# Neighbourhood attention: the high/low split of the keys handled in two column halves across ScalarE and VectorE, with matching semaphore counts

A Trainium2 kernel in raw Bass, reviewed for correctness before it was run.

## The reference

~~~python
import math
import jax
import jax.numpy as jnp
from jax import lax
import numpy as np
D_MODEL = 1024
BATCH = 1
SEQ = 1024
DEPTH = 1
GRID_W = 64
CTX_LEN = 256
EPS = 1e-6
HY_WIDTH = D_MODEL // 2
HY_ORDER = 2
SHORT_CONV = 3
FILT_BANDS = 8
FILT_EMB = 1 + 2 * FILT_BANDS
FILT_HIDDEN = 64
DECAY_TARGET = 1e-2
FAST_DECAY_PCT = 0.3
SLOW_DECAY_PCT = 1.5
NA_HEADS = 8
NA_HEAD_DIM = 64
NA_WIDTH = NA_HEADS * NA_HEAD_DIM
NA_WIN_H = 8
NA_WIN_W = 16
NA_COL_BLOCK = 16
NA_COL_BAND = 32
N_EXPERTS = 16
EC_CAPACITY = 2
D_FF_EXPERT = 2816
COL_Q = 3 * HY_WIDTH
COL_K = COL_Q + NA_WIDTH
COL_V = COL_K + NA_WIDTH
COL_G_HY = COL_V + NA_WIDTH
COL_G_NA = COL_G_HY + D_MODEL
P_IN = COL_G_NA + D_MODEL
kernel_name = 'hybrid_hyena_natten_ec_dit_block'
def _rmsnorm(x, g):
    x32 = x.astype(jnp.float32)
    y = x32 * lax.rsqrt(jnp.mean(x32 * x32, axis=-1, keepdims=True) + EPS)
    return y.astype(x.dtype) * g
def _modulate(h, shift, scale):
    return h * (1.0 + scale) + shift
def _heads(t):
    return t.reshape(t.shape[0], t.shape[1], NA_HEADS, NA_HEAD_DIM)
def _short_conv(u, w, b):
    L = u.shape[1]
    pad = SHORT_CONV // 2
    up = jnp.pad(u, ((0, 0), (pad, pad), (0, 0)))
    y = b
    for j in range(SHORT_CONV):
        y = y + up[:, j:j + L] * w[j]
    return y
def _hyena_filters(L, w1, b1, w2, b2, w3, freq):
    pos = jnp.arange(L, dtype=jnp.float32)
    t = pos / max(L - 1, 1)
    omega = 2.0 * math.pi * pos / L
    bands = jnp.linspace(1e-4, FILT_BANDS - 1, FILT_BANDS, dtype=jnp.float32)
    ang = omega[:, None] * bands[None, :]
    feats = jnp.concatenate([t[:, None], jnp.cos(ang), -jnp.sin(ang)], axis=-1)
    h = jnp.sin(freq * (feats @ w1 + b1))
    h = jnp.sin(freq * (h @ w2 + b2))
    h = (h @ w3).astype(jnp.float32).reshape(L, 2, HY_ORDER, HY_WIDTH)
    max_decay = math.log(DECAY_TARGET) / FAST_DECAY_PCT
    min_decay = math.log(DECAY_TARGET) / SLOW_DECAY_PCT
    deltas = jnp.linspace(min_decay, max_decay, HY_WIDTH, dtype=jnp.float32)
    decay = jnp.exp(-t[:, None] * jnp.abs(deltas)[None, :])
    return h * decay[:, None, None, :]
def _bidir_long_conv(u, h_past, h_future, skip):
    L = u.shape[1]
    k = jnp.concatenate([h_past, jnp.zeros_like(h_past[:1]), h_future[:0:-1]], axis=0)
    u32 = u.astype(jnp.float32)
    U = jnp.fft.rfft(u32, n=2 * L, axis=1)
    K = jnp.fft.rfft(k, axis=0)
    y = jnp.fft.irfft(U * K[None], n=2 * L, axis=1)[:, :L]
    return (y + u32 * skip.astype(jnp.float32)).astype(u.dtype)
def _hyena_mixer(z, short_w, short_b, skip, w1, b1, w2, b2, w3, freq):
    u = _short_conv(z, short_w, short_b)
    v, x1, x2 = jnp.split(u, 3, axis=-1)
    filt = _hyena_filters(z.shape[1], w1, b1, w2, b2, w3, freq)
    y = x1 * _bidir_long_conv(v, filt[:, 0, 0], filt[:, 1, 0], skip[0])
    y = x2 * _bidir_long_conv(y, filt[:, 0, 1], filt[:, 1, 1], skip[1])
    return y
def _na_latent(q, k, v, kc, vc, rpb):
    B, L = q.shape[0], q.shape[1]
    rows = L // GRID_W
    kh = min(NA_WIN_H, rows)
    n_cb = GRID_W // NA_COL_BLOCK
    n_loc = kh * NA_COL_BAND
    scale = NA_HEAD_DIM ** -0.5
    qg = q.reshape(B, rows, GRID_W, NA_HEADS, NA_HEAD_DIM)
    kg = k.reshape(B, rows, GRID_W, NA_HEADS, NA_HEAD_DIM)
    vg = v.reshape(B, rows, GRID_W, NA_HEADS, NA_HEAD_DIM)
    q_cols = np.arange(GRID_W).reshape(n_cb, NA_COL_BLOCK)
    band_start = np.clip(q_cols[:, 0] - NA_WIN_W // 2, 0, GRID_W - NA_COL_BAND)
    band_cols = band_start[:, None] + np.arange(NA_COL_BAND)[None, :]
    win_start = np.clip(q_cols - NA_WIN_W // 2, 0, GRID_W - NA_WIN_W)
    kcol = band_cols[:, None, :]
    in_win = (kcol >= win_start[:, :, None]) & (kcol < win_start[:, :, None] + NA_WIN_W)
    ci = np.clip(kcol - q_cols[:, :, None] + NA_WIN_W - 1, 0, 2 * NA_WIN_W - 2)
    def row_block(r):
        rs = jnp.clip(r - NA_WIN_H // 2, 0, rows - kh)
        q_r = lax.dynamic_index_in_dim(qg, r, axis=1, keepdims=False)
        q_r = q_r.reshape(B, n_cb, NA_COL_BLOCK, NA_HEADS, NA_HEAD_DIM)
        k_band = lax.dynamic_slice_in_dim(kg, rs, kh, axis=1)[:, :, band_cols]
        v_band = lax.dynamic_slice_in_dim(vg, rs, kh, axis=1)[:, :, band_cols]
        s_loc = jnp.einsum('bnqhd,bknchd->bhnqkc', q_r, k_band).astype(jnp.float32) * scale
        ri = rs + jnp.arange(kh) - r + NA_WIN_H - 1
        bias = rpb[:, ri[None, None, :, None], ci[:, :, None, :]].astype(jnp.float32)
        s_loc = jnp.where(in_win[:, :, None, :], s_loc + bias, -jnp.inf)
        s_ctx = jnp.einsum('bnqhd,bmhd->bhnqm', q_r, kc).astype(jnp.float32) * scale
        s = jnp.concatenate([s_loc.reshape(B, NA_HEADS, n_cb, NA_COL_BLOCK, n_loc), s_ctx], axis=-1)
        p = jax.nn.softmax(s, axis=-1).astype(v.dtype)
        p_loc = p[..., :n_loc].reshape(B, NA_HEADS, n_cb, NA_COL_BLOCK, kh, NA_COL_BAND)
        o = (jnp.einsum('bhnqkc,bknchd->bnqhd', p_loc, v_band)
             + jnp.einsum('bhnqm,bmhd->bnqhd', p[..., n_loc:], vc))
        return o.reshape(B, GRID_W, NA_WIDTH)
    out = lax.map(row_block, jnp.arange(rows))
    return out.transpose(1, 0, 2, 3).reshape(B, L, NA_WIDTH)
def _ctx_attention(q, k, v):
    B, M = q.shape[0], q.shape[1]
    s = jnp.einsum('bqhd,bkhd->bhqk', q, k).astype(jnp.float32) * (NA_HEAD_DIM ** -0.5)
    p = jax.nn.softmax(s, axis=-1).astype(v.dtype)
    return jnp.einsum('bhqk,bkhd->bqhd', p, v).reshape(B, M, NA_WIDTH)
def _merge(z, hy_out, na_out, w_branch_hy, w_branch_na, w_out):
    a = hy_out @ w_branch_hy
    b = na_out @ w_branch_na
    g_hy = jax.nn.sigmoid(z[..., COL_G_HY:COL_G_NA])
    g_na = jax.nn.sigmoid(z[..., COL_G_NA:P_IN])
    return (g_hy * a + g_na * b) @ w_out
def _ec_ffn(h, w_router, w_gate, w_up, w_down):
    B, L, _ = h.shape
    cap = EC_CAPACITY * L // N_EXPERTS
    aff = jax.nn.softmax((h @ w_router).astype(jnp.float32), axis=-1)
    g, idx = lax.top_k(jnp.swapaxes(aff, 1, 2), cap)
    g_e, idx_e = jnp.swapaxes(g, 0, 1), jnp.swapaxes(idx, 0, 1)
    b_ix = jnp.arange(B)[None, :, None]
    x_e = h[b_ix, idx_e]
    def expert(args):
        xe, wg, wu, wd = args
        return (jax.nn.silu(xe @ wg) * (xe @ wu)) @ wd
    y_e = lax.map(expert, (x_e, w_gate, w_up, w_down))
    return jnp.zeros_like(h).at[b_ix, idx_e].add(g_e[..., None].astype(h.dtype) * y_e)
def setup_inputs(seed: int = 0) -> dict:
    key = jax.random.key(seed)
    ks = jax.random.split(key, 28)
    def nrm(k, shape, s):
        return jax.random.normal(k, shape, jnp.float32) * s
    return {
        'x': nrm(ks[0], (BATCH, SEQ, D_MODEL), 1.0),
        'c': nrm(ks[1], (BATCH, D_MODEL), 1.0),
        'ctx': nrm(ks[2], (BATCH, CTX_LEN, D_MODEL), 1.0),
        'c_ctx': nrm(ks[3], (D_MODEL,), 1.0),
        'w_mod': nrm(ks[4], (DEPTH, D_MODEL, 6 * D_MODEL), 0.2 * D_MODEL ** -0.5),
        'b_mod': nrm(ks[5], (DEPTH, 6 * D_MODEL), 0.01),
        'norm1_g': 1.0 + nrm(ks[6], (DEPTH, D_MODEL), 0.05),
        'norm2_g': 1.0 + nrm(ks[7], (DEPTH, D_MODEL), 0.05),
        'w_in': nrm(ks[8], (DEPTH, D_MODEL, P_IN), D_MODEL ** -0.5),
        'b_in': nrm(ks[9], (DEPTH, P_IN), 0.01),
        'hy_short_w': nrm(ks[10], (DEPTH, SHORT_CONV, 3 * HY_WIDTH), 0.5),
        'hy_short_b': nrm(ks[11], (DEPTH, 3 * HY_WIDTH), 0.01),
        'hy_skip': nrm(ks[12], (DEPTH, HY_ORDER, HY_WIDTH), 0.5),
        'filt_w1': nrm(ks[13], (DEPTH, FILT_EMB, FILT_HIDDEN), FILT_EMB ** -0.5),
        'filt_b1': nrm(ks[14], (DEPTH, FILT_HIDDEN), 0.1),
        'filt_w2': nrm(ks[15], (DEPTH, FILT_HIDDEN, FILT_HIDDEN), FILT_HIDDEN ** -0.5),
        'filt_b2': nrm(ks[16], (DEPTH, FILT_HIDDEN), 0.1),
        'filt_w3': nrm(ks[17], (DEPTH, FILT_HIDDEN, 2 * HY_ORDER * HY_WIDTH), 0.005),
        'filt_freq': 1.0 + nrm(ks[18], (DEPTH, FILT_HIDDEN), 0.1),
        'na_rpb': nrm(ks[19], (DEPTH, NA_HEADS, 2 * NA_WIN_H - 1, 2 * NA_WIN_W - 1), 0.1),
        'w_branch_hy': nrm(ks[20], (DEPTH, HY_WIDTH, D_MODEL), HY_WIDTH ** -0.5),
        'w_branch_na': nrm(ks[21], (DEPTH, NA_WIDTH, D_MODEL), NA_WIDTH ** -0.5),
        'w_out': nrm(ks[22], (DEPTH, D_MODEL, D_MODEL), D_MODEL ** -0.5),
        'w_router': nrm(ks[23], (DEPTH, D_MODEL, N_EXPERTS), D_MODEL ** -0.5),
        'w_gate': nrm(ks[24], (DEPTH, N_EXPERTS, D_MODEL, D_FF_EXPERT), D_MODEL ** -0.5),
        'w_up': nrm(ks[25], (DEPTH, N_EXPERTS, D_MODEL, D_FF_EXPERT), D_MODEL ** -0.5),
        'w_down': nrm(ks[26], (DEPTH, N_EXPERTS, D_FF_EXPERT, D_MODEL), D_FF_EXPERT ** -0.5),
        'final_g': 1.0 + nrm(ks[27], (D_MODEL,), 0.05),
    }
def reference(x, c, ctx, c_ctx, w_mod, b_mod, norm1_g, norm2_g, w_in, b_in, hy_short_w, hy_short_b,
              hy_skip, filt_w1, filt_b1, filt_w2, filt_b2, filt_w3, filt_freq, na_rpb, w_branch_hy,
              w_branch_na, w_out, w_router, w_gate, w_up, w_down, final_g):
    for i in range(DEPTH):
        last = i == DEPTH - 1
        hy_params = (hy_short_w[i], hy_short_b[i], hy_skip[i], filt_w1[i], filt_b1[i],
                     filt_w2[i], filt_b2[i], filt_w3[i], filt_freq[i])
        mod_x = jax.nn.silu(c) @ w_mod[i] + b_mod[i]
        mod_c = jax.nn.silu(c_ctx) @ w_mod[i] + b_mod[i]
        sh1, sc1, g1, sh2, sc2, g2 = jnp.split(mod_x[:, None, :], 6, axis=-1)
        csh1, csc1, cg1, csh2, csc2, cg2 = jnp.split(mod_c, 6)
        hx = _modulate(_rmsnorm(x, norm1_g[i]), sh1, sc1)
        hc = _modulate(_rmsnorm(ctx, norm1_g[i]), csh1, csc1)
        zx = hx @ w_in[i] + b_in[i]
        if last:
            kvc = hc @ w_in[i][:, COL_K:COL_G_HY] + b_in[i][COL_K:COL_G_HY]
            kc, vc = (_heads(t) for t in jnp.split(kvc, 2, axis=-1))
        else:
            zc = hc @ w_in[i] + b_in[i]
            kc, vc = _heads(zc[..., COL_K:COL_V]), _heads(zc[..., COL_V:COL_G_HY])
        hy_x = _hyena_mixer(zx[..., :COL_Q], *hy_params)
        na_x = _na_latent(_heads(zx[..., COL_Q:COL_K]), _heads(zx[..., COL_K:COL_V]),
                          _heads(zx[..., COL_V:COL_G_HY]), kc, vc, na_rpb[i])
        mix_x = _merge(zx, hy_x, na_x, w_branch_hy[i], w_branch_na[i], w_out[i])
        if not last:
            hy_c = _hyena_mixer(zc[..., :COL_Q], *hy_params)
            na_c = _ctx_attention(_heads(zc[..., COL_Q:COL_K]), kc, vc)
            mix_c = _merge(zc, hy_c, na_c, w_branch_hy[i], w_branch_na[i], w_out[i])
            ctx = ctx + cg1 * mix_c
            hc2 = _modulate(_rmsnorm(ctx, norm2_g[i]), csh2, csc2)
            ctx = ctx + cg2 * _ec_ffn(hc2, w_router[i], w_gate[i], w_up[i], w_down[i])
        x = x + g1 * mix_x
        hx2 = _modulate(_rmsnorm(x, norm2_g[i]), sh2, sc2)
        x = x + g2 * _ec_ffn(hx2, w_router[i], w_gate[i], w_up[i], w_down[i])
    return _rmsnorm(x, final_g)
_drawn_inputs = setup_inputs
def setup_inputs(seed=0):
    import zlib
    import numpy as np
    out = dict(_drawn_inputs(seed))
    spreads = {}
    factors = {'ctx': 200.0,
     'c_ctx': 200.0,
     'b_mod': 8.0,
     'norm1_g': 8.0,
     'norm2_g': 200.0,
     'w_in': 3.343,
     'b_in': 57.308,
     'hy_short_w': 3.199,
     'hy_short_b': 200.0,
     'hy_skip': 4.681,
     'filt_w1': 5.504,
     'filt_b1': 8.0,
     'filt_w2': 4.722,
     'filt_b2': 8.0,
     'filt_w3': 5.602,
     'filt_freq': 8.0,
     'na_rpb': 64.0,
     'w_branch_hy': 4.155,
     'w_branch_na': 200.0,
     'w_out': 3.47,
     'w_router': 8.0,
     'w_gate': 8.0,
     'w_up': 8.0,
     'w_down': 8.0}
    for name, (base, spread) in spreads.items():
        noise = np.random.default_rng([zlib.crc32(name.encode()), seed]).standard_normal(out[name].shape)
        drawn = base * np.exp(spread * noise) if base else spread * noise
        out[name] = jnp.asarray(drawn.astype(out[name].dtype))
    for name, factor in factors.items():
        out[name] = (out[name] * factor).astype(out[name].dtype)
    return out
~~~

## The kernel before

This version passed the check below.

Parts that the change does not touch are left out, as marked.

~~~python
import math
from contextlib import ExitStack
import numpy as np
import concourse.bass as bass
from concourse import mybir
F32 = mybir.dt.float32
F32R = mybir.dt.float32r
U32 = mybir.dt.uint32
ALU = mybir.AluOpType
ACT = mybir.ActivationFunctionType
AX_X = mybir.AxisListType.X
P = 128
T = 1024
D = 1024
CTX = 256
W = T + CTX
KD = D // P
TT = T // P
NT = W // P
EPS = 1e-6
HY = 512
HEADS, HD = 8, 64
GRID_W = 64
ROWS = T // GRID_W
WIN_H, WIN_W = 8, 16
E_N, CAP, FF = 16, 128, 2816
FC = 64
FEMB = 17
P_IN = 5 * D
NEG = -1.0e30
C_NORM1, C_BIN, C_SW, C_SB, C_SKIP, N_PAR = 0, 8, 48, 84, 96, 104
TWO_PI_HI = 6.28125
TWO_PI_LO = 2.0 * math.pi - TWO_PI_HI
ROUND = 1.5 * 2.0 ** 23
MOD_CHUNKS = 6 * D // 512
MOD_EARLY = 2 * D // 512
UNIT = 256
CH_UNIT = UNIT // P
class Tally:
# ... lines 40 to 44 left out
    def wait(self, but=0):
        self.eng.wait_ge(self.sem, self.turn + self.done - but)
    def then_wait(self, ins):
        self.inc(ins)
# ... lines 49 to 55 left out
class Maker:
    def __init__(self, nc, ctx, phase=""):
        self.nc, self.ctx, self.phase = nc, ctx, phase
    def sb(self, name, shape, dt=F32, side="left"):
        return self.ctx.enter_context(self.nc.sbuf_tensor(self.phase + name, shape, dt, side=side))
    def psum(self, name, shape):
        return self.ctx.enter_context(self.nc.psum_tensor(self.phase + name, shape, F32))
    def sem(self, name):
        return self.ctx.enter_context(self.nc.semaphore(name))
# ... lines 65 to 71 left out
def modulate_and_norm(nc, sems, a, keep):
    h_hi, h_lo, par, ident, c_silu = keep["h_hi"], keep["h_lo"], keep["par"], keep["ident"], keep["c_silu"]
    NC = MOD_EARLY
    with ExitStack() as ctx:
# ... lines 76 to 110 left out
        with nc.Block() as block:
            @block.sync
            def _(sp):
# ... lines 114 to 122 left out
                for dst, name in ((feats[:], "feats"), (w1[:], "filt_w1"), (w2[:], "filt_w2"),
                                  (mlp_col[:, 0:3], "filt_cols")):
                    sp.dma_start(dst, a[name]).then_inc(mlp_in, 16)
                w_src = a["w_mod"].rearrange("(p k) (n c) -> n p k c", k=KD, c=512)
                x_src, ctx_src = (a[n].rearrange("(t p) d -> p t d", p=P) for n in ("x", "ctx"))
# ... lines 128 to 142 left out
            def _(pe):
                pe.wait_ge(rows_in, 6 * 16)
                pe.transpose(ps_col[:, 0:N_PAR], par_rows[:], ident[0:N_PAR, 0:N_PAR]).then_inc(par_done, 1)
                def mlp(w, src):
                    for th in range(2):
                        pe.matmul(ps_x[0:FC, th, :], w, src[:, th * 512:(th + 1) * 512], start=True, stop=True
# ... lines 149 to 207 left out
            def _(dve):
# ... lines 209 to 255 left out
                for n, (k, g) in enumerate(fills):
# ... lines 257 to 259 left out
                    dve.tensor_tensor(h_lo[:, k, cols], h_full[:, n % 2, 0:nt * P], h_hi[:, k, cols].bitcast(F32),
                                      ALU.subtract).then_inc(lo_done, 1)
SEG_HY, SEG_Q, SEG_K, SEG_V, SEG_G = (0, 6), (6, 2), (8, 2), (10, 2), (12, 8)
N_UNITS = P_IN // UNIT
def project(nc, sems, a, keep, v_tok):
    h_hi, h_lo, par = keep["h_hi"], keep["h_lo"], keep["par"]
    with ExitStack() as ctx:
# ... lines 267 to 287 left out
        with nc.Block() as block:
            @block.sync
            def _(sp):
# ... lines 291 to 294 left out
                def load(u, s):
                    sp.wait_ge(lo_ready, u + 1)
                    sp.dma_start(w_raw[:, s], src[u]).then_inc(w_in[s], 16)
                def store_conv(u):
                    for c in range(CH_UNIT):
                        sp.wait_ge(conv_ready, CH_UNIT * u + c + 3)
                        sp.dma_start(u_d[CH_UNIT * u + c], conv[:, c, :]).then_inc(stored[c], 16)
                def store_stage(n, dst, c0, cols):
                    for c in range(CH_UNIT):
                        sp.wait_ge(evacuated, n + (5 if cols == W else 2 * c + 2) + 8)
                        sp.dma_start(dst[c0 + c, :, 0:cols], stage[:, c, 0:cols]).then_inc(stored[c], 16)
                sp.sem_inc(stored[0], 16)
                sp.sem_inc(stored[1], 16)
# ... lines 308 to 330 left out
            def _(pe):
# ... lines 332 to 368 left out
                for s in range(2):
                    begin(SEG_V[0] + s)
                    for tp in range(NT // 2):
                        n = n_v + 5 * s + tp
                        pe.wait_ge(evacuated, n + 1)
                        for t in range(2):
                            o = ps[:, n % 8, t * UNIT:(t + 1) * UNIT]
                            tok = slice((2 * tp + t) * P, (2 * tp + t + 1) * P)
                            pe.matmul(o, ones[:], bv_row[:, s * UNIT:(s + 1) * UNIT], start=True, stop=False)
                            for k in range(KD):
# ... lines 379 to 387 left out
            def _(act):
                act.sem_inc(evacuated, 8)
                def split(s, i, before):
                    act.wait_ge(w_in[s], 16 * i + 16)
                    if before is not None:
                        act.wait_ge(z_done, before + 4)
                    act.activation(w_hi[:, s], w_raw[:, s], ACT.Copy).then_inc(hi_ready, 1)
                def evacuate(n, bank, out, func, bias, scale=1.0):
                    act.wait_ge(z_done, n + 5)
                    act.activation(out, ps[:, bank, :], func, bias=bias, scale=scale).then_inc(evacuated, 1)
                def own_bias(c, ch, count):
                    act.activation(bias[:, c:c + 1], par[:, bass.ds(C_BIN + ch, 1)], ACT.Copy).then_inc(bias_ready, 1)
                    act.wait_ge(bias_ready, count)
                    return bias[:, c:c + 1]
# ... lines 402 to 437 left out
                for s in range(2):
                    split(1 - s, (SEG_V[0] + s + 1) // 2, n_v + 5 * s)
                    for tp in range(NT // 2):
                        n = n_v + 5 * s + tp
                        act.wait_ge(z_done, n + 5)
                        act.activation(v_tok[:, 2 * tp:2 * tp + 2, s * UNIT:(s + 1) * UNIT],
                                       ps[:, n % 8, :].rearrange("p (t c) -> p t c", t=2), ACT.Copy
                                       ).then_inc(evacuated, 1)
                def gates(i, s, last=False):
# ... lines 447 to 461 left out
            def _(dve):
# ... lines 463 to 471 left out
                def split(u, s):
                    dve.wait_ge(hi_ready, u + 1)
                    dve.tensor_tensor(w_lo[:, s], w_raw[:, s], w_hi[:, s].bitcast(F32), ALU.subtract
                                      ).then_inc(lo_ready, 1)
                split(0, 0)
# ... lines 477 to 503 left out
T_ROWS = 14
T_MIN = -6
HALF = P // 2
CTX0 = 5 * P
def attend(nc, sems, a, keep, v_tok, na_t):
    ident = keep["ident"]
    with ExitStack() as ctx:
        m = Maker(nc, ctx, "attn_")
        q_raw = m.sb("q_raw", [P, 2, T])
        k_raw = m.sb("k_raw", [P, 2, W])
        q_two = m.sb("q_two", [P, 2, T], F32R)
        k_hi, k_lo = m.sb("k_hi", [P, 2, W], F32R), m.sb("k_lo", [P, 2, W], F32R)
        t_raw = m.sb("t_raw", [P, 2, T_ROWS, GRID_W])
        table = m.sb("table", [P, 2, T_ROWS, GRID_W])
# ... lines 518 to 528 left out
        qk_in, t_in = ([sems(f"{n}{s}") for s in range(2)] for n in ("qk_in", "t_in"))
        mask_in = sems("mask_in")
        q_high, k_high, q_split, k_split, tables, scored, max_ready, exps, turned = (
            sems(n) for n in ("q_high", "k_high", "q_split", "k_split", "tables", "scored", "max_ready", "exps", "turned"))
        copied, filled, used, step, zeros = (
            sems(n) for n in ("probs_copied", "filled", "used", "c_dve_step", "zeros"))
        PAIRS, UNITS = HEADS // 2, 2 * TT
        FILLS = UNITS + TT
        def f_unit(n):
            return n + max(n - TT - 2, 0)
        def f_turn(i):
            return min(UNITS, i + TT + 3) + i
        def blocks(i):
            r0, n = key_rows(i)
            out = [(b, r0 // 2 + b) for b in range(n // 2)]
            if n % 2:
                out.append((4, r0 // 2 + 4))
            return out
        with nc.Block() as block:
            @block.sync
            def _(sp):
                qk = a["qk_d"].rearrange("(w g p) t -> w g p t", w=2, p=HD)
                sp.dma_start(mask[:], a["na_mask"]).then_inc(mask_in, 16)
                rpb = a["rpb"]
                for g in range(HEADS):
                    hh = g % 2
                    if g >= 2:
                        sp.wait_ge(k_split, g - 1)
                        sp.wait_ge(q_split, g - 1)
                    for half in range(2):
                        rows = slice(half * HALF, (half + 1) * HALF)
                        sp.dma_start(q_raw[rows, hh], qk[0, g][:, 0:T]).then_inc(qk_in[hh], 16)
                        sp.dma_start(k_raw[rows, hh], qk[1, g]).then_inc(qk_in[hh], 16)
                    if g >= 2:
                        sp.wait_ge(tables, g - 1)
                    for half in range(2):
                        src = bass.AP(rpb.tensor, (g * 15 + 1 - half) * P + 1, [[1, GRID_W], [P, T_ROWS], [1, GRID_W]])
                        sp.dma_start(t_raw[half * HALF:(half + 1) * HALF, hh], src).then_inc(t_in[hh], 16)
                for dst, name in ((keep["h2"][0:FC, :], "hidden_d"), (keep["w3"][0:FC, :], "filt_w3"),
                                  (keep["dft"][:], "dft"), (keep["idft"][:], "idft")):
                    sp.dma_start(dst, a[name]).then_inc(keep["hyena_in"], 16)
                sp.wait_ge(qk_in[0], 64 * PAIRS)
                sp.wait_ge(t_in[0], 32 * PAIRS)
                sp.sem_inc(qk_in[0], 64)
                sp.sem_inc(t_in[0], 32)
            @block.tensor
            def _(pe):
                pe.sem_inc(scored, 1)
                pe.sem_inc(turned, 2)
                pe.sem_inc(filled, 2)
                def turn_probs(j, n):
                    pe.wait_ge(exps, UNITS * j + n + 3)
                    pe.wait_ge(copied, UNITS * j + n + 1)
                    for b, _ in blocks(n % TT) + [(5, 0), (6, 0)]:
                        mm = pe.transpose(ps_t[:, b // 4, (b % 4) * P:(b % 4 + 1) * P],
                                          prob[:, n % 2, b * P:(b + 1) * P], ident[:])
                    mm.then_inc(turned, 1)
                def scores(j, s):
                    i, hh = s % TT, s // TT
                    r0, rows = key_rows(i)
                    if i == 0:
                        pe.wait_ge(k_split, 2 * j + hh + 1)
                        pe.wait_ge(q_split, 2 * j + hh + 1)
                    cols = [(0, r0 * GRID_W, 512), (512, T, CTX)]
                    if rows > WIN_H:
                        cols = [(0, r0 * GRID_W, 512), (512, r0 * GRID_W + 512, GRID_W), (576, T, CTX)]
                    pe.wait_ge(exps, UNITS * j + s + 1)
                    for o, c, w in cols:
                        for x, k in enumerate((k_hi, k_lo)):
                            mm = pe.matmul(ps_s[:, s % 2, o:o + w], q_two[:, hh, i * P:(i + 1) * P],
                                           k[:, hh, c:c + w], start=(x == 0), stop=(x == 1))
                    mm.then_inc(scored, 1)
                def head_cols(tile, j, hh):
                    at = j * P + hh * HD
                    return v_tok[:, tile, at:at + HD] if isinstance(at, int) else v_tok[:, tile, bass.ds(at, HD)]
                def product(j, n):
                    pe.wait_ge(copied, UNITS * j + n + 2)
                    f = f_unit(n)
                    pe.wait_ge(used, FILLS * j + f + 1)
                    todo = blocks(n % TT) + [(5, TT), (6, TT + 1)]
                    for x, (b, tile) in enumerate(todo):
                        mm = pe.matmul(ps_o[:, f % 2, 0:HD], prob_t[:, n % 2, b, :],
                                       head_cols(tile, j, n // TT),
                                       start=(x == 0), stop=(x == len(todo) - 1))
                    mm.then_inc(filled, 1)
                def turn_out(j, i):
                    f = f_turn(i)
                    pe.wait_ge(used, FILLS * j + max(f_unit(TT + i) + 3, f + 1))
                    pe.transpose(ps_o[:, f % 2, 0:P], na[:, i, :], ident[:]).then_inc(filled, 1)
                def at_step(j, s, now, before):
                    if s >= 2 and now:
                        turn_probs(j, s - 2)
                    elif s < 2 and before:
                        turn_probs(j - 1, UNITS + s - 2)
                    if now:
                        scores(j, s)
                    if s == 3 and before:
                        turn_out(j - 1, TT - 2)
                        turn_out(j - 1, TT - 1)
                    if s >= 3 and now:
                        product(j, s - 3)
                    elif s < 3 and before:
                        product(j - 1, UNITS + s - 3)
                        turn_out(j - 1, TT + s - 5)
                    if s >= TT + 5 and now:
                        turn_out(j, s - TT - 5)
                for s in range(UNITS):
                    at_step(0, s, True, False)
                with pe.Fori(1, PAIRS) as j:
                    for s in range(UNITS):
                        at_step(j, s, True, True)
                for s in range(4):
                    at_step(PAIRS, s, False, True)
            @block.scalar
            def _(act):
                act.sem_inc(exps, 2)
                act.sem_inc(copied, 1)
                act.wait_ge(zeros, 1)
                def high(hh, which):
                    dst, src, done = ((q_two, q_raw, q_high), (k_hi, k_raw, k_high))[which]
                    act.activation(dst[:, hh], src[:, hh], ACT.Copy).then_inc(done, 1)
                act.wait_ge(qk_in[0], 64)
                high(0, 0)
                high(0, 1)
                def copy_probs(j, n):
                    lo = 4 if key_rows(n % TT)[1] > WIN_H else 5
                    act.wait_ge(turned, UNITS * j + n + 3)
                    if n >= 2:
                        act.wait_ge(filled, FILLS * j + f_unit(n - 2) + 3)
                    elif not (isinstance(j, int) and j == 0):
                        act.wait_ge(filled, FILLS * (j - 1) + f_unit(UNITS + n - 2) + 3)
                    act.activation(prob_t[:, n % 2, 0:4, :], ps_t[:, 0, :].rearrange(
                        "p (b q) -> p b q", q=P), ACT.Copy)
                    act.activation(prob_t[:, n % 2, lo:7, :], ps_t[:, 1, (lo - 4) * P:3 * P].rearrange(
                        "p (b q) -> p b q", q=P), ACT.Copy).then_inc(copied, 1)
                def exponentials(j, s):
                    n, w = s, key_rows(s % TT)[1] * GRID_W
                    act.wait_ge(max_ready, UNITS * j + n + 1)
                    act.wait_ge(turned, UNITS * j + n + 1)
                    act.activation(prob[:, n % 2, 0:w], score[:, n % 2, 0:w], ACT.Exp,
                                   bias=top[:, n % 2, 2:3], accum_out=sums[:, n % 4, 0:1])
                    act.activation(prob[:, n % 2, CTX0:CTX0 + CTX], ps_s[:, n % 2, w:w + CTX], ACT.Exp,
                                   bias=top[:, n % 2, 2:3], accum_out=sums[:, n % 4, 1:2]).then_inc(exps, 1)
                def at_step(j, s, now, before):
                    if now:
                        if s in (1, TT + 1):
                            nh = s // TT
                            act.wait_ge(qk_in[1 - nh], 64 * (j + nh) + 64)
                            act.wait_ge(scored, UNITS * j + TT * nh + 1)
                            high(1 - nh, 0)
                        if s in (3, TT + 3):
                            high(1 - s // TT, 1)
                    if s >= 2 and now:
                        copy_probs(j, s - 2)
                    elif s < 2 and before:
                        copy_probs(j - 1, UNITS + s - 2)
                    if now:
                        exponentials(j, s)
                for s in range(UNITS):
                    at_step(0, s, True, False)
                with act.Fori(1, PAIRS) as j:
                    for s in range(UNITS):
                        at_step(j, s, True, True)
                for s in range(2):
                    at_step(PAIRS, s, False, True)
            @block.vector
            def _(dve):
                dt = Tally(dve, step)
                dve.sem_inc(used, 2)
                dve.memset(prob[:, :, 9 * GRID_W:CTX0], 0.0).then_inc(zeros, 1)
                dve.memset(keep["w3"][FC:P, :], 0.0)
                dve.memset(keep["h2"][FC:P, :], 0.0)
                dve.memset(edged[0:HALF, :, WIN_H], NEG)
                dve.memset(edged[HALF:P, :, 0], NEG)
                dve.wait_ge(mask_in, 16)
                def low_q(turn, hh):
                    dve.wait_ge(q_high, 2 * turn + hh + 1)
                    dve.tensor_tensor(q_two[HALF:P, hh], q_raw[HALF:P, hh], q_two[HALF:P, hh].bitcast(F32),
                                      ALU.subtract).then_inc(q_split, 1)
                def low_k(turn, hh):
                    dve.wait_ge(k_high, 2 * turn + hh + 1)
                    dve.tensor_tensor(k_lo[:, hh], k_raw[:, hh], k_hi[:, hh].bitcast(F32), ALU.subtract
                                      ).then_inc(k_split, 1)
                def make_table(turn, hh):
                    dve.wait_ge(t_in[hh], 32 * turn + 32)
                    dt.then_wait(dve.tensor_tensor(table[:, hh], t_raw[:, hh, :, ::-1], mask[:].unsqueeze(1).broadcast_to(
                        [P, T_ROWS, GRID_W]), ALU.add))
                    for part, first in ((slice(0, HALF), 0), (slice(HALF, P), 1)):
                        src = table[part, hh, first - WIN_H // 2 - T_MIN:first + WIN_H // 2 - T_MIN]
                        dt.inc(dve.tensor_scalar(edged[part, hh, first:first + WIN_H], src, 1.0, None, ALU.mult))
                    dt.wait()
                    dve.sem_inc(tables, 1)
                low_q(0, 0)
                low_k(0, 0)
                make_table(0, 0)
                def maxima(j, s):
                    n, i, hh = s, s % TT, s // TT
                    r0, rows = key_rows(i)
                    w = rows * GRID_W
                    first = r0 - 2 * i - T_MIN
                    bias = edged[:, hh] if rows > WIN_H else table[:, hh, first:first + WIN_H]
                    dve.wait_ge(scored, UNITS * j + n + 2)
                    dt.inc(dve.reduce_max(top[:, n % 2, 1:2], ps_s[:, n % 2, w:w + CTX], AX_X))
                    dt.then_wait(dve.tensor_tensor_reduce(score[:, n % 2, 0:w], ps_s[:, n % 2, 0:w],
                                                         bias.rearrange("p r c -> p (r c)"), 1.0, -3.0e38,
                                                         ALU.add, ALU.max, top[:, n % 2, 0:1]))
                    dve.tensor_scalar(top[:, n % 2, 2:3], top[:, n % 2, 0:1], top[:, n % 2, 1:2], -1.0,
                                      ALU.max, ALU.mult).then_inc(max_ready, 1)
                def keep_out(j, i):
                    f = f_turn(i)
                    dve.wait_ge(filled, FILLS * j + f + 3)
                    dve.tensor_scalar(na_t[:, j, i * P:(i + 1) * P], ps_o[:, f % 2, 0:P], 1.0, None,
                                      ALU.mult).then_inc(used, 1)
                def normalize(j, n):
                    i = n % TT
                    f = f_unit(n)
                    dt.then_wait(dve.tensor_tensor(sums[:, n % 4, 2:3], sums[:, n % 4, 0:1],
                                                   sums[:, n % 4, 1:2], ALU.add))
                    dt.then_wait(dve.reciprocal(sums[:, n % 4, 3:4], sums[:, n % 4, 2:3]))
                    dve.wait_ge(filled, FILLS * j + f + 3)
                    dve.tensor_scalar(na[:, i, n // TT * HD:(n // TT + 1) * HD], ps_o[:, f % 2, 0:HD],
                                      sums[:, n % 4, 3:4], None, ALU.mult).then_inc(used, 1)
                def at_step(j, s, now, before):
                    if now:
                        maxima(j, s)
                        if s % TT in (2, 4, 5):
                            make = {2: low_q, 4: low_k, 5: make_table}[s % TT]
                            make(j + s // TT, 1 - s // TT)
                    if s <= 3 and before:
                        for i in [TT + s - 6] + [TT - 2, TT - 1] * (s == 3):
                            keep_out(j - 1, i)
                    if s >= TT + 6 and now:
                        keep_out(j, s - TT - 6)
                    if s >= 3 and now:
                        normalize(j, s - 3)
                    elif s < 3 and before:
                        normalize(j - 1, UNITS + s - 3)
                for s in range(UNITS):
                    at_step(0, s, True, False)
                with dve.Fori(0, PAIRS - 1) as turn:
                    dt.enter(turn, 6 + 4 * UNITS)
                    for s in range(UNITS):
                        at_step(turn + 1, s, True, True)
                    dt.leave(PAIRS - 1)
                for s in range(4):
                    at_step(PAIRS, s, False, True)
BLK = 256
NB = T // BLK
HALF_C = HY // 2
PASSES = 4
def hyena(nc, sems, a, keep, y_t):
    par, ident, c_silu = keep["par"], keep["ident"], keep["c_silu"]
    with ExitStack() as ctx:
        m = Maker(nc, ctx, "hyena_")
        h2, w3, dft, idft, consts_in = (keep[n] for n in ("h2", "w3", "dft", "idft", "hyena_in"))
# ... lines 784 to 794 left out
        A_BANKS = 3
# ... lines 796 to 808 left out
        for q in range(PASSES):
            for i in range(NB):
                a_order += [("seg", q, i, pl) for pl in range(4)]
                if i % 2 == 0:
                    a_order += [("turn", q, i), ("turn", q, i + 1)]
                a_order += [("input", q, i // 2, pl) for pl in (i % 2 * 2, i % 2 * 2 + 1)]
        a_at = {what: n for n, what in enumerate(a_order)}
        PER_A = len(a_order) // PASSES
        def split(p):
            return p // 2, p % 2
        with nc.Block() as block:
# ... lines 820 to 859 left out
            def _(pe):
# ... lines 861 to 866 left out
                def taps(q, i):
                    o, h = split(q)
                    for s in range(2):
# ... lines 870 to 872 left out
                        for d in range(2):
                            at = (2 * d + o) * HY + h * HALF_C
                            mm = pe.matmul(ps_tap[:, s, d * HALF_C:(d + 1) * HALF_C],
                                           h2[:, (2 * i + s) * P:(2 * i + s + 1) * P],
                                           w3[:, at:at + HALF_C], start=True, stop=True)
                        mm.then_inc(tap_done, 1)
                taps(0, 0)
                for p in range(-1, PASSES):
                    q = p + 1
                    for i in range(NB):
                        if q < PASSES:
# ... lines 884 to 897 left out
                            if i % 2 == 0:
                                for b in (i, i + 1):
                                    to = bank(("turn", q, b))
                                    for t in range(2):
                                        for c in range(2):
# ... lines 903 to 905 left out
                        if p >= 0:
                            n = NB * p + i
                            half = n % 2
                            pe.wait_ge(w_mod_in, 16 * n + 16)
                            if half == 0 and n:
                                pe.wait_ge(mod_added, n // 2)
                            for k in range(KD // 2):
                                mm = pe.matmul(ps_mod[0:2, :], c_silu[:, half * KD // 2 + k, :], w_mod[:, k, :],
                                               start=(half == 0 and k == 0), stop=(half == 1 and k == KD // 2 - 1))
                            mm.then_inc(mod_done, 1)
                        if q < PASSES:
                            pe.wait_ge(a_used, a_at["turn", q, i // 2 * 2 + 1] + 1)
                            for pl in (i % 2 * 2, i % 2 * 2 + 1):
                                to = bank(("input", q, i // 2, pl)).rearrange("p (b c) -> p b c", b=2)
# ... lines 920 to 936 left out
            def _(act):
                for n, what in enumerate(a_order):
                    kind, q, i = what[0:3]
                    h, src = q % 2, ps_a[:, n % A_BANKS, :].rearrange("p (x c) -> p x c", x=2)
                    if kind == "turn":
                        out = u_tok[:, 2 * i:2 * i + 2, :]
                    elif kind == "seg":
                        if q >= 2 and i == 0:
                            act.wait_ge(y_ready, NB * (q - 2) + NB)
                        out = win[:, h, :, i, what[3], :]
                    else:
                        out = uf[:, h, 2 * i:2 * i + 2, what[3], :]
                    act.wait_ge(a_done, n + 1)
                    act.activation(out, src, ACT.Copy).then_inc(a_used, 1)
            @block.vector
            def _(dve):
# ... lines 953 to 1036 left out
def merge(nc, sems, a, y_t, na_t, m_t):
    with ExitStack() as ctx:
# ... lines 1039 to 1049 left out
        with nc.Block() as block:
# ... lines 1051 to 1083 left out
            def _(act):
                def split(s, i, d):
                    act.wait_ge(w_in[s], 32 * i + 32)
                    act.wait_ge(branched, 2 * d + 2)
                    act.activation(b_hi[:, s], b_raw[:, s], ACT.Copy).then_inc(bh_ready, 1)
                split(0, 0, 0)
                for b, src in enumerate((y_t, na_t)):
                    for k in range(4):
                        act.activation(in_hi[:, b, k, :], src[:, k, :], ACT.Copy).then_inc(in_hi_ready, 1)
                with act.Fori(0, KD // 2 - 1) as i:
                    split(1, i, 2 * i + 1)
# ... lines 1095 to 1097 left out
            def _(dve):
# ... lines 1099 to 1118 left out
                for b, src in enumerate((y_t, na_t)):
                    for k in range(4):
                        dve.wait_ge(in_hi_ready, 4 * b + k + 1)
                        dve.tensor_tensor(in_lo[:, b, k, :], src[:, k, :], in_hi[:, b, k, :].bitcast(F32),
                                          ALU.subtract).then_inc(in_lo_ready, 1)
                with dve.Fori(0, KD // 2 - 1) as i:
                    dt.enter(i, 8)
# ... lines 1126 to 1132 left out
def project_out(nc, sems, a, keep, m_t, logits):
    ident = keep["ident"]
    with ExitStack() as ctx:
# ... lines 1136 to 1157 left out
        with nc.Block() as block:
            @block.sync
            def _(sp):
# ... lines 1161 to 1164 left out
                for dst, at in ((g1_row, 2 * D), (shift_row, 3 * D), (scale_row, 4 * D)):
                    sp.dma_start(dst[:], bass.AP(mod.tensor, at, [[0, P], [1, D]])).then_inc(rows_in, 16)
                sp.dma_start(gain_row[:], bass.AP(a["norm2_g"].tensor, 0, [[0, P], [1, D]])).then_inc(rows_in, 16)
                sp.dma_start(router[:], a["w_router"].rearrange("(k p) e -> p k e", p=P)).then_inc(rows_in, 16)
# ... lines 1169 to 1190 left out
            def _(pe):
# ... lines 1192 to 1194 left out
                def out(t, s, first=False):
# ... lines 1196 to 1205 left out
                    mm.then_inc(projected, 1)
                def turn(t, s):
                    pe.wait_ge(normed, t + 3)
                    pe.wait_ge(copied, t + 1)
# ... lines 1210 to 1232 left out
            def _(act):
                act.sem_inc(copied, 1)
                act.sem_inc(x1_ready, 2)
                for k in range(KD):
                    act.wait_ge(wo_in[k // 4], 32)
                    act.activation(w_hi[:, k, :], w_raw[:, k, :], ACT.Copy).then_inc(wo_hi, 1)
                act.wait_ge(gain_used, 1)
                with act.Fori(0, TT // 2) as i:
                    for s in range(2):
# ... lines 1242 to 1248 left out
                        act.wait_ge(routed, t + 1)
                        act.activation(h2_t[:, s].rearrange("p k q -> p (k q)"), ps_h[:], ACT.Copy).then_inc(copied, 1)
            @block.vector
            def _(dve):
# ... lines 1253 to 1255 left out
                def split(t, s):
                    src = m_t[:, :, bass.ds(t * P, P)] if not isinstance(t, int) else m_t[:, :, t * P:(t + 1) * P]
                    dve.wait_ge(projected, t + 1)
                    dt.then_wait(dve.tensor_scalar(m_hi[:, s], src, 1.0, None, ALU.mult))
                    dve.tensor_tensor(m_lo[:, s], src, m_hi[:, s].bitcast(F32), ALU.subtract).then_inc(m_split, 1)
                def residual(t, s, i):
                    dve.wait_ge(projected, t + 3)
# ... lines 1263 to 1292 left out
CHUNKS = [(c, min(512, FF - c)) for c in range(0, FF, 512)]
UNITS = []
# ... lines 1295 to 1300 left out
N_U = len(UNITS)
RAW = 11
PARTS = 3
assert N_U % RAW == 0 and N_U % PARTS == 0
LAST_OF = {(name, c): u for u, (name, c, q, parts) in enumerate(UNITS) if q == parts - 1}
# ... lines 1306 to 1316 left out
def choose(nc, sems, a, keep, logits, raw, raw_in, gate_col, idx_col):
    ident = keep["ident"]
    with ExitStack() as ctx:
# ... lines 1320 to 1331 left out
        with nc.Block() as block:
# ... lines 1333 to 1350 left out
            def _(dve):
# ... lines 1352 to 1354 left out
                dt.then_wait(dve.reduce_max(top[:], lg, AX_X))
                dve.tensor_tensor(aff[:], lg, wide(top), ALU.subtract).then_inc(shifted, 1)
                dve.wait_ge(exped, 1)
                dt.then_wait(dve.reduce_sum(total[:], aff[:], AX_X))
# ... lines 1359 to 1373 left out
def experts(nc, sems, a, keep, raw, raw_in, gate_col, idx_col):
    ident = keep["ident"]
    with ExitStack() as ctx:
# ... lines 1377 to 1395 left out
        N_C = len(CHUNKS)
# ... lines 1397 to 1411 left out
        with nc.Block() as block:
# ... lines 1413 to 1443 left out
            def _(pe):
                pe.sem_inc(used, 3)
                pe.sem_inc(turned_h, 1)
                def turn_x(half, count):
                    pe.wait_ge(x_parts, count + 1)
                    for k in range(4):
# ... lines 1450 to 1504 left out
            def _(act):
                act.sem_inc(silu_done, 2)
                def high_x(count):
                    half = count[1]
                    act.wait_ge(turned_x, count[0] + 1)
                    act.activation(xt_hi[:, 4 * half:4 * half + 4, :], ps_x[:].rearrange("p (k q) -> p k q", q=P),
                                   ACT.Copy).then_inc(x_high, 1)
                high_x((0, 0))
                high_x((1, 1))
                with act.Fori(0, E_N) as e:
                    for u in range(N_U):
                        act.wait_ge(raw_in[u % RAW], 48 * e + 16 * (u // RAW) + 16)
                        act.wait_ge(used, N_U * e + u + 1)
                        act.activation(w_hi[:, u % PARTS], raw[:, u % RAW], ACT.Copy).then_inc(hi_ready, 1)
                        for what, c in after(u):
                            if what == "silu":
# ... lines 1521 to 1524 left out
                            elif what == "turned":
                                n = CHUNKS[c][1] // P
                                act.wait_ge(turned_h, N_C * e + c + 2)
                                act.activation(ht_hi[:, c % 2, 0:n], ps_h[:, 0:n * P].rearrange(
                                    "p (k q) -> p k q", q=P), ACT.Copy).then_inc(h_high, 1)
                            elif what == "turned_x":
                                high_x((2 * e + 2 + c, c))
            @block.vector
            def _(dve):
# ... lines 1534 to 1537 left out
                dve.sem_inc(y_ready, 1)
                def low_x(count, half):
                    dve.wait_ge(x_high, count + 1)
                    view = xt_lo[:, 4 * half:4 * half + 4, :]
# ... lines 1542 to 1547 left out
                with dve.Fori(0, E_N) as e:
                    for u in range(N_U):
                        dve.wait_ge(hi_ready, N_U * e + u + 1)
                        dve.tensor_tensor(w_lo[:, u % PARTS], raw[:, u % RAW], w_hi[:, u % PARTS].bitcast(F32),
                                          ALU.subtract).then_inc(lo_ready, 1)
                        for what, c in after(u):
                            if what == "multiply":
# ... lines 1555 to 1571 left out
def last_norm(nc, sems, a, out):
    with ExitStack() as ctx:
# ... lines 1574 to 1579 left out
        GROUP = TT // 2
# ... lines 1581 to 1583 left out
        with nc.Block() as block:
            @block.sync
            def _(sp):
                src, dst = a["acc_d"].rearrange("(t p) d -> p t d", p=P), out[0].rearrange("(t p) d -> t p d", p=P)
                for g in range(2):
                    for t in range(g * GROUP, (g + 1) * GROUP, 2):
                        sp.dma_start(x[:, t:t + 2], src[:, t:t + 2]).then_inc(x_in[g], 16)
                sp.dma_start(gain[:], bass.AP(a["final_g"].tensor, 0, [[0, P], [1, D]])).then_inc(gain_in, 16)
                for t in range(TT):
                    sp.wait_ge(out_ready, t + 1)
                    sp.dma_start(dst[t], o[:, t]).then_inc(stored, 16)
                sp.wait_ge(stored, 16 * TT)
            @block.scalar
# ... lines 1597 to 1619 left out
def program(nc, a, out):
    with ExitStack() as ctx:
        m = Maker(nc, ctx)
        sems = m.sem
        for name, shape in (("mod_d", (2, 6 * D)), ("hidden_d", (FC, T)), ("u_d", (3 * HY, T)), ("qk_d", (2 * HY, W)), ("g_d", (2 * D, T)),
                            ("acc_d", (T, D)), ("h2_d", (T, D))):
            a[name] = nc.dram_tensor(name, shape, F32, kind="Internal").ap()
# ... lines 1627 to 1664 left out
def laid_out(inputs):
# ... lines 1666 to 1678 left out
    arrays["na_mask"] = np.tile(np.where(seen, 0.0, NEG).astype(np.float32), (2, 1))
# ... lines 1680 to 1697 left out
def kernel(**inputs):
# ... lines 1699 to 1702 left out
    a = {k[3:]: nc.dram_tensor(k, v.shape, mybir.dt.from_np(v.dtype), kind="ExternalInput").ap()
         for k, v in arrays.items()}
    out = nc.dram_tensor("out", (1, T, D), F32, kind="ExternalOutput").ap()
# ... lines 1706 to 1708 left out
~~~

## The change

Each head's keys are split into a rounded high part, made by ScalarE, and a remainder, made by VectorE. The change cuts each 1280-column pass into two 640-column passes and places them in consecutive steps, so that no single step carries a full-width copy or subtraction. VectorE can start on the first half while ScalarE still owes the second. `k_high` and `k_split` now count two per head, and the waits on SyncE, TensorE and VectorE are rescaled to match.

~~~diff
--- before.py
+++ after.py
@@ -552,9 +552,9 @@
                 rpb = a["rpb"]
                 for g in range(HEADS):
                     hh = g % 2
                     if g >= 2:
-                        sp.wait_ge(k_split, g - 1)
+                        sp.wait_ge(k_split, 2 * g - 2)
                         sp.wait_ge(q_split, g - 1)
                     for half in range(2):
                         rows = slice(half * HALF, (half + 1) * HALF)
                         sp.dma_start(q_raw[rows, hh], qk[0, g][:, 0:T]).then_inc(qk_in[hh], 16)
@@ -586,9 +586,9 @@
                 def scores(j, s):
                     i, hh = s % TT, s // TT
                     r0, rows = key_rows(i)
                     if i == 0:
-                        pe.wait_ge(k_split, 2 * j + hh + 1)
+                        pe.wait_ge(k_split, 4 * j + 2 * hh + 2)
                         pe.wait_ge(q_split, 2 * j + hh + 1)
                     cols = [(0, r0 * GRID_W, 512), (512, T, CTX)]
                     if rows > WIN_H:
                         cols = [(0, r0 * GRID_W, 512), (512, r0 * GRID_W + 512, GRID_W), (576, T, CTX)]
@@ -644,13 +644,17 @@
                 act.sem_inc(exps, 2)
                 act.sem_inc(copied, 1)
                 act.wait_ge(zeros, 1)
                 def high(hh, which):
-                    dst, src, done = ((q_two, q_raw, q_high), (k_hi, k_raw, k_high))[which]
-                    act.activation(dst[:, hh], src[:, hh], ACT.Copy).then_inc(done, 1)
+                    if which:
+                        cols = slice((which - 1) * W // 2, which * W // 2)
+                        act.activation(k_hi[:, hh, cols], k_raw[:, hh, cols], ACT.Copy).then_inc(k_high, 1)
+                    else:
+                        act.activation(q_two[:, hh], q_raw[:, hh], ACT.Copy).then_inc(q_high, 1)
                 act.wait_ge(qk_in[0], 64)
                 high(0, 0)
                 high(0, 1)
+                high(0, 2)
                 def copy_probs(j, n):
                     lo = 4 if key_rows(n % TT)[1] > WIN_H else 5
                     act.wait_ge(turned, UNITS * j + n + 3)
                     if n >= 2:
@@ -675,10 +679,10 @@
                             nh = s // TT
                             act.wait_ge(qk_in[1 - nh], 64 * (j + nh) + 64)
                             act.wait_ge(scored, UNITS * j + TT * nh + 1)
                             high(1 - nh, 0)
-                        if s in (3, TT + 3):
-                            high(1 - s // TT, 1)
+                        if s % TT in (2, 3):
+                            high(1 - s // TT, s % TT - 1)
                     if s >= 2 and now:
                         copy_probs(j, s - 2)
                     elif s < 2 and before:
                         copy_probs(j - 1, UNITS + s - 2)
@@ -704,12 +708,13 @@
                 def low_q(turn, hh):
                     dve.wait_ge(q_high, 2 * turn + hh + 1)
                     dve.tensor_tensor(q_two[HALF:P, hh], q_raw[HALF:P, hh], q_two[HALF:P, hh].bitcast(F32),
                                       ALU.subtract).then_inc(q_split, 1)
-                def low_k(turn, hh):
-                    dve.wait_ge(k_high, 2 * turn + hh + 1)
-                    dve.tensor_tensor(k_lo[:, hh], k_raw[:, hh], k_hi[:, hh].bitcast(F32), ALU.subtract
-                                      ).then_inc(k_split, 1)
+                def low_k(turn, hh, half):
+                    cols = slice(half * W // 2, (half + 1) * W // 2)
+                    dve.wait_ge(k_high, 4 * turn + 2 * hh + half + 1)
+                    dve.tensor_tensor(k_lo[:, hh, cols], k_raw[:, hh, cols], k_hi[:, hh, cols].bitcast(F32),
+                                      ALU.subtract).then_inc(k_split, 1)
                 def make_table(turn, hh):
                     dve.wait_ge(t_in[hh], 32 * turn + 32)
                     dt.then_wait(dve.tensor_tensor(table[:, hh], t_raw[:, hh, :, ::-1], mask[:].unsqueeze(1).broadcast_to(
                         [P, T_ROWS, GRID_W]), ALU.add))
@@ -718,9 +723,10 @@
                         dt.inc(dve.tensor_scalar(edged[part, hh, first:first + WIN_H], src, 1.0, None, ALU.mult))
                     dt.wait()
                     dve.sem_inc(tables, 1)
                 low_q(0, 0)
-                low_k(0, 0)
+                low_k(0, 0, 0)
+                low_k(0, 0, 1)
                 make_table(0, 0)
                 def maxima(j, s):
                     n, i, hh = s, s % TT, s // TT
                     r0, rows = key_rows(i)
@@ -750,11 +756,16 @@
                                       sums[:, n % 4, 3:4], None, ALU.mult).then_inc(used, 1)
                 def at_step(j, s, now, before):
                     if now:
                         maxima(j, s)
-                        if s % TT in (2, 4, 5):
-                            make = {2: low_q, 4: low_k, 5: make_table}[s % TT]
-                            make(j + s // TT, 1 - s // TT)
+                        if 2 <= s % TT <= 5:
+                            at = (j + s // TT, 1 - s // TT)
+                            if s % TT == 2:
+                                low_q(*at)
+                            elif s % TT == 5:
+                                make_table(*at)
+                            else:
+                                low_k(*at, s % TT - 3)
                     if s <= 3 and before:
                         for i in [TT + s - 6] + [TT - 2, TT - 1] * (s == 3):
                             keep_out(j - 1, i)
                     if s >= TT + 6 and now:
~~~

## The check

The check is the build for the chip, then a run in the instruction-level simulator with its race detector on. The run must end, and the outputs must be finite and agree with the reference within bounds. The ways it can end:

A. it passes
B. a data race: two accesses to the same memory (SBUF, PSUM or DRAM) that nothing orders, a PSUM bank conflict among them
C. a semaphore race: a wait that different increments can meet, or an increment or clear that is not ordered with a wait and can change what the wait sees
D. deadlock or hang: instructions wait on each other for ever, whether the build finds the cycle, the simulator stops, or the run times out
E. NaN or inf turns up in an output or on the way
F. wrong values: finite, but they differ from the reference by more than the check allows
G. a read of memory that was never written or still holds another tile's data, or an access out of bounds
H. the build refuses the kernel: no space, an operand or instruction that the hardware rules do not allow, or a check of the builder such as low-precision accumulation
I. the chip stops the program with an error

## The review, before the run

**Counts.** Head g = 2j + hh, and each head now adds 2 to both `k_high` and `k_split`.

- ScalarE adds 2 to `k_high` in the prologue, then 4 per turn at s = 2, 3, 10 and 11. The total is 2 + 4·4 = 18.
- VectorE waits with `4 * turn + 2 * hh + half + 1`, which is 2g + half + 1. The prologue needs 1 and 2. Steps 3 and 4 pass (j, 1) and need 4j + 3 and 4j + 4. Steps 11 and 12 pass (j + 1, 0) and need 4j + 5 and 4j + 6. The last turn needs 17 and 18, and both arrive.
- TensorE waits with `4 * j + 2 * hh + 2`, which is 2(g + 1), so both halves are done. The largest value is 16 of the 18 posted.
- SyncE waits with `2 * g - 2`, which is 2(g − 1), so heads 0 to g − 2 are complete. That includes head g − 2, the previous owner of `k_raw[:, hh]`.

Each of the two semaphores has one incrementing engine, so no other increment can satisfy these waits.

**Column ranges.** `slice((which - 1) * W // 2, which * W // 2)` gives 0:640 and 640:1280. `low_k` with half 0 and 1 gives the same two ranges. `s % TT - 1` is 1 or 2 and `s % TT - 3` is 0 or 1. The context columns 1024 to 1279 lie in the second half, and TensorE waits for that half too.

**`k_hi` reused earlier.** This place deserves the least trust, because the first half is now overwritten at step 2 instead of step 3. The guard is already at step 1 or TT + 1: `act.wait_ge(scored, UNITS * j + TT * nh + 1)`. `scored` starts at 1, so the wait proves that UNITS·j + TT·nh units have finished. For nh = 0 this covers every unit of head 2j − 1, and for nh = 1 every unit of head 2j. Those heads were the last readers of the buffer now being written. Both `high` calls follow this wait in ScalarE's order.

**`k_raw` arrival.** The wait `64 * (j + nh) + 64` on `qk_in` also sits at step 1 and covers all four DMAs of the head. SyncE's closing increments satisfy the spare head at the end of the last turn.

**`k_lo` reused.** VectorE writes it after `k_high`, which follows ScalarE's `scored` wait. VectorE's own `maxima(j, 3)` has also waited for later scores.

**Overlap between halves.** VectorE may read `k_hi` columns 0:640 while ScalarE writes 640:1280, but these bytes are disjoint. The second subtraction waits for its own `k_high` increment. TensorE sees `k_hi` through `k_split`, after both engines.

**Deadlock.** At step 3 `maxima` needs unit 3 scored, and `scores` there waits for `exps` of unit 1. ScalarE has therefore finished step 1, and its step 2 begins with `high`, which has no new wait. At step 4 the same chain shows `exps` of unit 2, so the second `high` comes next on ScalarE. The load of the next head needs a `k_split` already posted: g = 2 needs 2, from the prologue; g = 3 needs 4, from step 4 of turn 0.

**Other bookkeeping.** `low_k` does not touch the `Tally`, so `dt.enter(turn, 6 + 4 * UNITS)` still matches two tables at 3 increments plus 4 per unit. `low_q` and `make_table` keep steps 2 and 5, and the `q_high`, `q_split` and `tables` counts are unchanged.

**Operands and numerics.** All `low_k` operands start at partition 0 and have equal shape. The F32R-to-F32 bitcast on a column slice is already used for `h_hi`. Every element gets the same copy and subtraction as before, so results do not move. No tile is added.

Chances: A 95, B 1.5, C 0.5, D 1, E 0.3, F 0.7, G 0.3, H 0.6, I 0.1.

Forecast: A

## The result

The version passed the check.

## Which parts matter

Each of these was run through the same check:

- the change without its part at lines 556 to 556 (from `sp.wait_ge(k_split, g - 1)`) of the kernel before: failed with a data race ("RaceCondition: Single-core race (core 0) / WRITE(attn_k_raw) without proper synchronization with prior op READ(attn_k_raw) which is DVE instruction #132, but this WRITE is only synchronized with DVE instructions through #131. The current op is SDMA packets on HWDGE queue of SP (qSPDynamicHW) engines 0,1,2,3,4,5,6,7,8,9,10,11,12,13,14,15 (#93 on engine 0). / Prior Instruction I-4273 : DVE TensorTensor wait:S[k_high]>=2 out=[dt.float32r@attn_k_lo_set+640:[[2560, 128], [1, 640]]] in=[dt.float32@attn_k_raw_set+640:[[2560, 128], [1, 640]], dt.float32@attn_k_h")
- the change without its part at lines 648 to 653 (from `dst, src, done = ((q_two, q_raw, q_high), (k_hi, k_raw, k_high))[which`) of the kernel before: was refused by the build ("IndexError: tuple index out of range /   line 642, in attend: @block.scalar /   line 688, in _: at_step(0, s, True, False)")

## Why

The change keeps the work the same and doubles two counters, so it needs every wait on `k_high` and `k_split` rescaled and every column still covered once.

**Reloading `k_raw`.** SyncE overwrites `k_raw[:, hh]` for head g, where VectorE last read head g − 2. Each head now posts two increments on `k_split`, so `sp.wait_ge(k_split, 2 * g - 2)` means that heads 0 to g − 2 are complete. For g = 2 the threshold is 2, and both prologue calls must have ended.

The run with the old `g - 1` left in decides this place. For g = 2 the wait passes at 1, after only the first half of head 0. The report names the unordered reader: a VectorE subtraction with `wait:S[k_high]>=2`, working at offset +640. By `4 * turn + 2 * hh + half + 1`, the value 2 belongs only to `low_k(0, 0, 1)` in the prologue. The load is synchronised "only" through #131, while the reader is #132. The old `q_split` wait does not help, because `low_q(0, 0)` comes before both key halves on VectorE.

**One function for three passes.** `high` is now called with `which` equal to 0, 1 or 2. The other run restored the old body and also dropped the added prologue call `high(0, 2)`. Its two-entry tuple was then indexed with 2 by `high(1 - s // TT, s % TT - 1)`, which first happens at s = 3. The build stopped with the IndexError from `at_step(0, s, True, False)`. That shows the parts are tied together, but it says nothing about ordering.

**VectorE behind ScalarE.** ScalarE posts 2 on `k_high` in the prologue and 4 in each turn, at steps 2, 3, 10 and 11. VectorE's thresholds for head 2·turn + hh are 2·(2·turn + hh) + 1 and + 2, so each half waits for its own copy. The halves 0:640 and 640:1280 do not overlap, so one half may be subtracted while the other is copied. A threshold without the `half` term would let the second subtraction start before its `k_hi` columns exist (not run).

**TensorE behind VectorE.** `pe.wait_ge(k_split, 4 * j + 2 * hh + 2)` asks for both halves before unit 0 of a head. That is needed even for the first row block, because its context columns start at 1024, in the second half. The old threshold `2 * j + hh + 1` would have let head 0 read an unfinished `k_lo` (not run).

**Overwriting `k_hi` a step sooner.** The first half is now written at step 2 or 10. The guard, `act.wait_ge(scored, UNITS * j + TT * nh + 1)`, sits at step 1 or 9 on the same engine. `scored` starts at 1, so the guard proves that all UNITS·j + TT·nh earlier units are finished. That includes every unit of the head that last used the buffer. By step 2 or 10 the chain through VectorE gives the same cover: `exponentials` of the step before waited on `max_ready`, which VectorE posts after its own wait for that unit's `scored`.

**Progress.** The calls added at step 2 carry no new wait. VectorE asks for the first half at step 3 and the second at step 4, one step after ScalarE issues each. The largest threshold is 18, and 2 + 4·4 = 18 are posted.

**Not settled.** No run leaves out the TensorE rescaling, the VectorE thresholds or the moved step alone. Those rest on the counts above and on the full version passing.

## On a chip

No chip run is shown, so agreement on the chip is open; the ordering argument itself rests on semaphores in the code. Whether two half passes cost less time is open too: the Trainium skill, "ScalarE: Activation LUTs", gives each ACTIVATE a fixed cost besides its per-element cost, so ScalarE pays that cost twice per head for the keys.

## The review in hindsight

The forecast was right. The deciding step was to restate every threshold in heads: "SyncE waits with `2 * g - 2`, which is 2(g − 1), so heads 0 to g − 2 are complete." The run with the old SyncE threshold confirms that this line carries the reload of `k_raw`, and the tool names the second-half subtraction as the unprotected reader.

The review placed least trust in the earlier overwrite of `k_hi` and closed it with the `scored` wait at step 1 or 9. That reasoning agrees with the code, but no shown run tests it alone; the part shown to matter by a race was the `k_raw` reload, which the review treated under counts.

## What to carry to other kernels

When one pass becomes two that each increment the same semaphore, rewrite every wait on that semaphore in units of finished work, including the loader's wait far from the edited pass. A threshold left at the old scale still passes at run time, only too early: here the load could overwrite a buffer whose second half was still being read. Check the smallest trip by number, since g = 2 with a threshold of 1 already shows it.
